# A change to a kernel

A Trainium2 kernel in raw Bass. Each change is traced through the code before it is run; then its result is given, and at the end why.

## The inputs

From the reference program:

~~~python
D_MODEL = 1024
BATCH = 1
SEQ = 512
DEPTH = 2
D_MIX = D_MODEL
N_DIRS = 2
DN_HEADS = 4
DN_DK = 128
DN_DV = 128
DN_KEY = DN_HEADS * DN_DK
DN_VAL = DN_HEADS * DN_DV
DN_CONV = 5
DN_CHUNK = 64
HY_WIDTH = D_MIX - DN_VAL
HY_ORDER = 2
HY_SHORT = 3
HY_EMB = 33
HY_FILTER_HIDDEN = 64
HY_DIRS = 2
HY_FAST_DECAY_PCT = 0.3
HY_SLOW_DECAY_PCT = 1.5
HY_DECAY_TARGET = 1e-2
D_FF = 2816
RMS_EPS = 1e-6
_O_Q = DN_KEY
_O_K = 2 * DN_KEY
_O_V = _O_K + DN_VAL
_O_Z = _O_V + DN_VAL
_O_B = _O_Z + N_DIRS * DN_HEADS
_O_A = _O_B + N_DIRS * DN_HEADS
D_IN = _O_A + 3 * HY_WIDTH
IN_SPLITS = (_O_Q, _O_K, _O_V, _O_Z, _O_B, _O_A)
N_MIXERS = 2
N_ATTN_LAYERS = (DEPTH + 1) // 2
N_POOL_LAYERS = DEPTH // 2
GRID_W = 64
EPS = 1e-6
HEAD_DIM = 64
N_HEADS = D_MODEL // HEAD_DIM
N_KV_HEADS = 4
GQA_GROUP = N_HEADS // N_KV_HEADS
Q_BLOCK = 128
ROPE_THETA = 10000.0
ROPE_PAIRS = HEAD_DIM // 4
QKV_DIM = (N_HEADS + 2 * N_KV_HEADS) * HEAD_DIM
POOL_WINDOWS = (2, 4, 8, 16)
MEM_LEN = 256
def setup_inputs(seed=0):
    out = dict(first_inputs(seed))
    for name, value in second_inputs(seed + 1).items():
        if name != "x":
            out[name + "_2"] = value
    return out
def setup_inputs(seed=0):
    import zlib
    import numpy as np
    out = dict(_drawn_inputs(seed))
    spreads = {}
    factors = {'ffn1_norm': 2.858,
     'dn_norm': 4.247,
     'hy_f_freq': 7.313,
     'hy_norm': 2.939,
     'ffn2_norm': 4.752,
     'attn_norm_2': 5.619,
     'attn_q_gain_2': 8.0,
     'attn_k_gain_2': 8.0,
     'xattn_norm_2': 7.494,
     'mem_norm_2': 5.213,
     'ffn_conv_b_2': 8.218,
     'pool_norm_2': 2.741,
     'pool_scale_2': 2.694,
     'ffn_norm_2': 3.156}
    for name, (base, spread) in spreads.items():
        noise = np.random.default_rng([zlib.crc32(name.encode()), seed]).standard_normal(out[name].shape)
        drawn = base * np.exp(spread * noise) if base else spread * noise
        out[name] = __import__('jax').numpy.asarray(drawn.astype(out[name].dtype))
    for name, factor in factors.items():
        out[name] = (out[name] * factor).astype(out[name].dtype)
    return out
~~~

## The kernel

This version passes the check below. Parts that the changes do not touch are left out, as marked.

~~~python
import math
from contextlib import ExitStack, contextmanager
import numpy as np
import concourse.bass as bass
from concourse import mybir
F32 = mybir.dt.float32
F32R = mybir.dt.float32r
ACT = mybir.ActivationFunctionType
ALU = mybir.AluOpType
AXIS = mybir.AxisListType
P = 128
T = 512
D = 1024
DEPTH = 2
KD = D // P
# ... lines 16 to 18 left out
HEADS = 4
DIRS = 2
DN_CONV = 5
# ... lines 22 to 24 left out
HY_CONV = 3
# ... lines 26 to 28 left out
A_HEADS, A_KV, A_DIM = 16, 4, 64
MEM = 256
MT = MEM // P
X_HEADS, X_DIM = 4, 256
POOL_WINDOWS = (2, 4, 8, 16)
C_FFN1, C_MIX, C_FFN2 = 0, 8, 16
C_DNCONV = 24
C_HYCONV = C_DNCONV + 12 * DN_CONV
C_HYBIAS = C_HYCONV + 12 * HY_CONV
# ... lines 38 to 41 left out
N_COLS = C_DTB + 8
# ... lines 43 to 48 left out
class Stage:
    ended = []
    def __init__(self, nc, name, settle=False):
# ... lines 52 to 58 stand in the diff
        return self
    def sem(self, what):
        if what not in self.made:
            self.made[what] = self.sems.enter_context(self.nc.semaphore(f"{self.name}_{what}"))
        return self.made[what]
    def sb(self, name, shape, dtype=F32):
        return self.ctx.enter_context(self.nc.sbuf_tensor(f"{self.name}_{name}", shape, dtype))
    def __exit__(self, *exc):
        self.block.__exit__(*exc)
        if exc[0] is None:
# ... lines 69 to 81 left out
    def free():
# ... lines 83 to 88 left out
    def sem(self, what):
        return self.stage.sem(self.prefix + what)
class Steps:
    def __init__(self, eng, sem):
        self.eng, self.sem, self.count, self.base = eng, sem, 0, 0
    def then_wait(self, ins):
        ins.then_inc(self.sem, 1)
        self.count += 1
        self.eng.wait_ge(self.sem, self.base + self.count)
    @contextmanager
    def loop(self, i, turns, per_turn):
        before, self.base, self.count = self.base + self.count, self.base + self.count + i * per_turn, 0
        yield
        assert self.count == per_turn, self.count
        self.base, self.count = before + turns * per_turn, 0
# ... lines 104 to 111 left out
UNIT = 2 * KD * P
# ... lines 113 to 116 left out
class Early:
    def __init__(self, nc, ctx, m, name, src, first, slots=(0, 1), kind=None, ahead=AHEAD):
        self.nc, self.m, self.src, self.first, self.slots, self.kind = nc, m, src, first, slots, kind
# ... lines 120 to 123 left out
    def load(self, sp, S, turns=None):
        for slot in self.slots:
            if turns is not None:
                sp.wait_ge(S.sem(f"w_split{slot}"), turns)
            sp.dma_start(self.m.w_raw[:, slot, :], self.src[self.first + slot]).then_inc(self.loaded[slot], 16)
    def load_more(self, sp, S):
        for slot in range(2):
            sp.wait_ge(S.sem("next_split"), slot + 1)
            sp.dma_start(self.m.w_raw[:, slot, :], self.src[self.first + 2 + slot]).then_inc(self.more[slot], 16)
    def split_act(self, act, S, used=None, slot=0):
        if used is not None:
            act.wait_ge(*used)
        act.wait_ge(self.loaded[slot], 16)
        self.nc.scalar.activation(self.m.w_hi[:, slot, :], self.m.w_raw[:, slot, :], ACT.Copy)\
            .then_inc(S.sem("next_hi"), 1)
    def split_dve(self, dve, S, slot=0):
        dve.wait_ge(S.sem("next_hi"), slot + 1)
        self.nc.vector.tensor_tensor(self.m.w_lo[:, slot, :], self.m.w_raw[:, slot, :],
                                     self.m.w_hi[:, slot, :].bitcast(F32), ALU.subtract)\
            .then_inc(S.sem("next_split"), 1)
    def second_act(self, act, S, used=None):
# ... lines 145 to 149 left out
    def products(self, pe, S, mean=None):
        nc, m = self.nc, self.m
        pe.wait_ge(S.sem("next_split"), 1)
        if self.kind == "pairs":
# ... lines 154 to 159 left out
            if mean is None:
                pe.wait_ge(S.sem("squares"), 1)
# ... lines 162 to 164 left out
        elif self.kind == "rows":
# ... lines 166 to 171 left out
            pe.wait_ge(S.sem("squares"), 1)
# ... lines 173 to 175 left out
        elif self.kind == "pool":
# ... lines 177 to 179 left out
            pe.wait_ge(S.sem("squares"), 1)
            token_squares_pe(nc, m, m.ssq, 0)
    def out_products(self, pe, S, slot, j, tiles=range(KD // 2, KD), start=True):
# ... lines 183 to 188 left out
class Ring:
    def __init__(self, S, m, early):
        self.raw, self.hi, self.lo, self.early = m.w_raw, m.w_hi, m.w_lo, early
        for slot in range(2):
# ... lines 193 to 195 left out
    def loads(self, sp, S, src, first, turns, base, width=UNIT):
        with sp.Fori(0, turns) as i:
            for slot in range(2):
                sp.wait_ge(S.sem(f"w_split{slot}"), i + base)
                sp.dma_start(self.raw[:, slot, 0:width], src[first + 2 * i + slot])\
                    .then_inc(S.sem(f"w_loaded{slot}"), 16)
    def begin_act(self, act, nc, S):
        act.sem_inc(S.sem("w_hi0"), 1)
        if self.early.kind is not None:
            act.sem_inc(S.sem("w_hi1"), 1)
# ... lines 206 to 208 left out
    def begin_dve(self, dve, nc, S):
        dve.sem_inc(S.sem("w_split0"), 1)
        if self.early.kind is not None:
            dve.sem_inc(S.sem("w_split1"), 1)
        else:
            self.split_dve(dve, nc, S, 1, 0)
    def split_act(self, act, nc, S, slot, turn, width=UNIT):
        act.wait_ge(S.sem(f"w_loaded{slot}"), 16 * turn)
        nc.scalar.activation(self.hi[:, slot, 0:width], self.raw[:, slot, 0:width], ACT.Copy)\
            .then_inc(S.sem(f"w_hi{slot}"), 1)
    def split_dve(self, dve, nc, S, slot, turn, width=UNIT):
        dve.wait_ge(S.sem(f"w_hi{slot}"), turn + 1)
        nc.vector.tensor_tensor(self.lo[:, slot, 0:width], self.raw[:, slot, 0:width],
                                self.hi[:, slot, 0:width].bitcast(F32), ALU.subtract)\
            .then_inc(S.sem(f"w_split{slot}"), 1)
    def tile(self, slot, n):
        return self.hi[:, slot, n * P:(n + 1) * P], self.lo[:, slot, n * P:(n + 1) * P]
def square_dve(nc, m, steps, d, done=None):
    steps.then_wait(nc.vector.tensor_tensor(m.sq[:, :], m.x[:, d, :], m.x[:, d, :], ALU.mult))
    last = nc.vector.tensor_tensor(m.ssq[:, :], m.ssq[:, :], m.sq[:, :], ALU.add)
    if done is None:
        steps.then_wait(last)
    else:
        last.then_inc(done, 1)
def mean_square(nc, m):
# ... lines 234 to 243 stand in the diff
    steps.then_wait(nc.vector.scalar_tensor_tensor(tmp, square, eps, tmp, op0=ALU.add, op1=ALU.mult))
    steps.then_wait(nc.vector.tensor_scalar(tmp, tmp, -0.5, 1.5, ALU.mult, ALU.add))
    steps.then_wait(nc.vector.tensor_tensor(y, y, tmp, ALU.mult))
def hidden_act(act, nc, m, S, d, gain):
    act.wait_ge(S.sem("x_new"), d + 1)
    nc.scalar.activation(m.h_hi[:, d, :], m.x[:, d, :], ACT.Copy, scale=gain(d)).then_inc(S.sem("next_h_hi"), 1)
# ... lines 250 to 253 left out
def residual_dve(dve, nc, m, S, steps, d, psum, scale, gain, free=None):
    xd = m.x[:, d, :]
    nc.vector.scalar_tensor_tensor(xd, psum, scale, xd, op0=ALU.mult, op1=ALU.add).then_inc(S.sem("x_new"), 1)
    dve.wait_ge(S.sem("x_new"), d + 1)
    if free is not None:
        dve.sem_inc(free, 1)
    if d < KD - 1:
        square_dve(nc, m, steps, d)
    if gain is not None:
        hidden_dve(dve, nc, m, S, d, gain)
    if d == KD - 1:
# ... lines 265 to 272 stand in the diff
                [(j, k) for j in range(2) for k in left]:
            w_hi, w_lo = ring.tile(slot, j * KD + k)
            last = product3(nc, m.bank[bank + 2 * slot + j][:, :], w_hi, w_lo, *x_tiles(k),
                            start=(k == 0 and not begun), stop=(k == left[-1]))
            if k == left[-1]:
                last.then_inc(S.sem(f"w_used{slot}" if j else f"tile_done{slot}"), 1)
        if after is not None:
            after(slot)
def free_banks(dve, S, free="pair_free"):
    for slot in range(2):
        dve.sem_inc(S.sem(f"{free}{slot}"), 1)
def out_stage(nc, m, early, name, w, first, gain, then, renorm=None):
    turns = KD // 4
    with Stage(nc, name) as S:
        ring = Ring(S, m, early)
        @S.block.sync
        def _(sp):
            if early.more is None:
                ring.loads(sp, S, w, first + 2, turns - 1, 1)
            then.load(sp, S, turns)
        @S.block.tensor
        def _(pe):
            if renorm is not None:
                mean_square(nc, m).then_inc(S.sem("mean_square"), 1)
            for i in range(turns):
                pair_pe(pe, nc, m, S, ring, i, 0, lambda k: (m.o_hi[:, k, :], m.o_lo[:, k, :]), bank=OUT_BANK,
                        first=early.kind if i == 0 else None)
            then.products(pe, S)
        @S.block.scalar
        def _(act):
            ring.begin_act(act, nc, S)
# ... lines 304 to 309 stand in the diff
                    if i + 1 < turns:
                        act.wait_ge(S.sem(f"w_used{slot}"), i + 1)
                        ring.split_act(act, nc, S, slot, i + 1)
                    elif slot == 0:
                        then.split_act(act, S, (S.sem("w_used0"), turns))
                    hidden_act(act, nc, m, S, 4 * i + 2 * slot + 1, gain)
            then.second_act(act, S, (S.sem("w_used1"), turns))
        @S.block.vector
        def _(dve):
# ... lines 319 to 323 left out
            for i in range(turns):
                for slot in range(2):
                    for j in range(2):
# ... lines 327 to 330 left out
                        dve.wait_ge(S.sem(f"w_used{slot}" if j else f"tile_done{slot}"), i + 1)
# ... lines 332 to 339 left out
def gated_ffn(nc, m, early, name, w_pair, pair_first, w_down, down_first, scale, own_gain, gain, then, inner=None):
    half = NF // 2
    half_width = half * P
    turns = NF // 2
    sevens = turns - PLAIN
    th, kh, quarter = T // 2, KD // 2, KD // 2 * P
    first, later = slice(0, th), slice(th, T)
    B11, B21, B22, T1, T4, T2, T3 = range(7)
    P1, P2, U2, U3 = range(4)
    with Stage(nc, name) as S:
        ring = Ring(S, m, early)
# ... lines 351 to 380 left out
        def _(sp):
            ring.loads(sp, S, w_pair, pair_first + 2, turns - 1, 1)
            ring.loads(sp, S, w_down, down_first, KD, turns, half_width)
            if then is not None:
                then.load(sp, S, turns + KD)
        @S.block.tensor
        def _(pe):
# ... lines 388 to 398 left out
            def seven(r):
# ... lines 400 to 411 left out
                product(last_one, T3, summed(2)).then_inc(S.sem("w_used0"), 1)
            pair_pe(pe, nc, m, S, ring, 0, 0, h_tile, first="pairs", free="banks_free")
# ... lines 414 to 419 left out
            def down(d, b, i, split=False):
                pe.wait_ge(S.sem(f"down_free{b}"), i + 1)
                for slot in range(2):
                    pe.wait_ge(S.sem(f"w_split{slot}"), d + turns + 1)
# ... lines 424 to 430 left out
                    last.then_inc(S.sem(f"w_used{slot}"), 1)
# ... lines 432 to 440 left out
        def _(pool):
            with pool.Fori(0, sevens) as r:
                pool.wait_ge(S.sem("w_used0"), r + PLAIN)
# ... lines 444 to 458 left out
        def _(act):
# ... lines 460 to 468 left out
            def split_next(slot, i, width):
                act.wait_ge(S.sem(f"w_used{slot}"), i)
                ring.split_act(act, nc, S, slot, i, width)
            def quarters(i, r):
                act.wait_ge(S.sem("w_used0"), r + PLAIN)
# ... lines 474 to 482 left out
            def inside(r, i, width):
# ... lines 484 to 486 left out
                split_next(1, i + 1, width)
# ... lines 488 to 490 left out
                act.wait_ge(S.sem(f"act_raw{f % 2}"), f // 2 + 1)
                nc.scalar.activation(a_hi[:, f, :], a_raw[:, f, :], ACT.Copy).then_inc(S.sem("act_hi"), 1)
# ... lines 493 to 500 stand in the diff
            for n in (0, 1, 3):
                nc.scalar.activation(sum_hi[:, n, :, :], sum_raw[:, n, :, :], ACT.Copy).then_inc(S.sem("sums_hi"), 1)
            for k in range(kh):
                nc.scalar.activation(sum_hi[:, 2, k, :], sum_raw[:, 2, k, :], ACT.Copy, scale=own_gain(k))\
                    .then_inc(S.sem("sums_hi"), 1)
            quarters(PLAIN - 1, 0)
            with act.Fori(0, sevens - 1) as i:
                inside(i, i + (PLAIN - 1), UNIT)
                quarters(i + PLAIN, i + 1)
            inside(sevens - 1, turns - 2, UNIT)
            split_next(0, turns, half_width)
            silu(0, turns - 1)
            for f in range(9):
                act_hi(f)
            silu(1, turns - 1)
# ... lines 516 to 521 stand in the diff
                        act.wait_ge(S.sem(f"w_used{slot}"), d + turns + 1)
                        ring.split_act(act, nc, S, slot, d + turns + 1, half_width)
                    elif slot == 0:
                        then.split_act(act, S, (S.sem("w_used0"), turns + KD))
                hidden_act(act, nc, m, S, d, gain)
                if inner is not None:
                    if d:
                        act.wait_ge(S.sem("inner_summed"), d)
                    nc.scalar.activation(inner_sq, m.x[:, d, :], ACT.Square, scale=inner(d))\
# ... lines 531 to 533 left out
        def _(dve):
            steps = Steps(dve, S.sem("dve_steps"))
            ring.begin_dve(dve, nc, S)
# ... lines 537 to 543 stand in the diff
                    .then_inc(S.sem(f"gate_scaled{slot}"), 1)
            def gated_plain(slot, i):
                dve.wait_ge(S.sem(f"gate_silu{slot}"), i + 1)
                dve.wait_ge(S.sem(f"w_used{slot}"), i + 1)
# ... lines 548 to 550 left out
                dve.sem_inc(S.sem(f"banks_free{slot}"), 1)
            def scaled(r):
                dve.wait_ge(S.sem("w_used0"), r + PLAIN + 1)
# ... lines 554 to 559 left out
                nc.vector.tensor_tensor(gate[:, :], gate[:, :], m.rb[:, :], ALU.mult).then_inc(S.sem("gate_scaled0"), 1)
# ... lines 561 to 594 left out
            def act_rest(f):
                dve.wait_ge(S.sem("act_hi"), f + 1)
# ... lines 597 to 604 stand in the diff
                                                      op0=ALU.mult, op1=ALU.add)
            last.then_inc(S.sem("sums_raw"), 1)
# ... lines 607 to 632 left out
            with dve.Fori(0, sevens - 1) as i:
                inside(i, i + (PLAIN - 1), UNIT)
                quarters(i + 1, lambda: scaled(i), lambda: gated(i))
            inside(sevens - 1, turns - 2, UNIT)
            scaled(sevens - 1)
            ring.split_dve(dve, nc, S, 0, turns, half_width)
# ... lines 639 to 641 left out
            scaled_plain(1, turns - 1)
            gated_plain(1, turns - 1)
# ... lines 644 to 649 stand in the diff
                    ring.split_dve(dve, nc, S, 0, d + turns + 1, half_width)
                else:
                    then.split_dve(dve, S)
                dve.wait_ge(S.sem("w_used1"), d + turns + 1)
                total = (gate[:, :], m.root)[b]
                nc.vector.tensor_tensor(total, m.bank[4 + b][:, :], m.rb[:, :], ALU.mult)\
                    .then_inc(S.sem(f"down_free{b}"), 1)
                dve.wait_ge(S.sem(f"down_free{b}"), d // 2 + 2)
                residual_dve(dve, nc, m, S, steps, d, total, scale, gain)
                if inner is not None:
# ... lines 660 to 669 left out
def conv_ffn(nc, m, early, name, w_pair, pair_first, w_down, down_first, scale, gain, then, conv_column):
    half = NF // 2
    half_width = half * P
    turns = NF // 2
    with Stage(nc, name) as S:
        ring = Ring(S, m, early)
# ... lines 676 to 681 left out
        def _(sp):
            ring.loads(sp, S, w_pair, pair_first + 2, turns - 1, 1)
            ring.loads(sp, S, w_down, down_first, KD, turns, half_width)
            if then is not None:
                then.load(sp, S, turns + KD)
        @S.block.tensor
        def _(pe):
            h_tile = lambda k: (m.h_hi[:, k, :], m.h_lo[:, k, :])
            pair_pe(pe, nc, m, S, ring, 0, 0, h_tile, first="pairs", free="banks_free")
# ... lines 691 to 694 left out
            with pe.Fori(0, KD // 2) as i:
                for b in range(2):
                    pe.wait_ge(S.sem(f"down_free{b}"), i + 1)
                    for slot in range(2):
                        pe.wait_ge(S.sem(f"w_split{slot}"), 2 * i + b + turns + 1)
# ... lines 700 to 707 left out
                        last.then_inc(S.sem(f"w_used{slot}"), 1)
            for slot in range(2):
                pe.wait_ge(S.sem(f"banks_free{slot}"), turns + 1)
            if then is not None:
                then.products(pe, S)
            else:
                pe.wait_ge(S.sem("squares"), 1)
                token_squares_pe(nc, m, m.ssq, 0)
        @S.block.scalar
# ... lines 717 to 724 stand in the diff
                        nc.scalar.activation(conv_s[:, j, :], gate_s[:, j, :], ACT.Identity,
                                             scale=c(1), bias=c(3)).then_inc(S.sem(f"mid_tap{slot}{j}"), 1)
# ... lines 727 to 740 stand in the diff
                        act.wait_ge(S.sem(f"w_used{slot}"), d + turns + 1)
                        ring.split_act(act, nc, S, slot, d + turns + 1, half_width)
                    elif slot == 0 and then is not None:
                        then.split_act(act, S, (S.sem("w_used0"), turns + KD))
                if gain is not None:
                    hidden_act(act, nc, m, S, d, gain)
            if then is not None:
                then.second_act(act, S, (S.sem("w_used1"), turns + KD))
        @S.block.vector
        def _(dve):
            steps = Steps(dve, S.sem("dve_steps"))
            ring.begin_dve(dve, nc, S)
            free_banks(dve, S, "banks_free")
# ... lines 754 to 763 stand in the diff
                        dve.wait_ge(S.sem("act_ready1"), i + 1)
                    for j in range(2):
                        dve.wait_ge(S.sem(f"w_used{slot}" if j else f"tile_done{slot}"), i + 1)
                        nc.vector.tensor_tensor(gate_s[:, j, :], m.bank[2 * slot + j][:, :], m.rb[:, :], ALU.mult)\
                            .then_inc(S.sem(f"scaled{slot}{j}"), 1)
                    dve.wait_ge(S.sem(f"scaled{slot}1"), i + 1)
                    dve.sem_inc(S.sem(f"banks_free{slot}"), 1)
# ... lines 771 to 779 left out
                        else:
                            steps.then_wait(last)
# ... lines 782 to 795 stand in the diff
                    ring.split_dve(dve, nc, S, 0, d + turns + 1, half_width)
                elif then is not None:
                    then.split_dve(dve, S)
                dve.wait_ge(S.sem("w_used1"), d + turns + 1)
                residual_dve(dve, nc, m, S, steps, d, m.bank[4 + b][:, :], scale, gain, S.sem(f"down_free{b}"))
                if d < KD - 1:
                    ring.split_dve(dve, nc, S, 1, d + turns + 1, half_width)
            if then is not None:
# ... lines 804 to 825 left out
def token_root_act(act, nc, m, S):
    nc.scalar.activation(m.rms[:, 0:TT], m.bank[7][:, 0:TT], ACT.Sqrt, bias=m.eps[:, 0:1]).then_inc(S.sem("rms"), 1)
# ... lines 828 to 830 left out
def rows_pe(pe, nc, m, S, ring, turn, banks, x_tile, tiles, waits=None, ahead=0):
    for slot in range(2):
        pe.wait_ge(S.sem(f"w_split{slot}"), turn + 1)
        for t, k4 in [(t, k4) for k4 in range(4) for t in range(tiles)] if slot == 0 else \
                [(t, k4) for t in range(tiles) for k4 in range(4)]:
            k = 4 * slot + k4
            if waits is not None and t == 0:
# ... lines 838 to 848 left out
def attention(nc, m, io, early, gain, out_early, then):
    scale = float(A_DIM) ** -0.5
# ... lines 851 to 864 left out
    with ExitStack() as ctx:
        o_region(nc, ctx, m, "a")
        with Stage(nc, "attn") as S:
# ... lines 868 to 904 left out
            def _(sp):
                sp.dma_start(rope[:, :, :, :], io["c_rope"]).then_inc(S.sem("tables"), 16)
                sp.dma_start(gain_qk[:, :, :, :], io["a_gain"]).then_inc(S.sem("tables"), 16)
                ring.loads(sp, S, io["w_qkv"], 2, 2, 1)
                out_early.load(sp, S, 3)
                for h in range(A_HEADS):
                    slot, loaded = h % 4, S.sem(f"q_c{h % 4}")
                    sp.wait_ge(S.sem("q_moved"), h + 1)
                    if h >= 4:
                        sp.wait_ge(S.sem("scores_t"), TT * (h - 3))
                    sp.dma_start(q_c[0:A_DIM, slot, :].bitcast(F32), q_s[0:A_DIM, h % 4, :].bitcast(F32)).then_inc(loaded, 16)
                    sp.wait_ge(S.sem("c_lo"), h + 1)
                    for part in range(2):
                        sp.dma_start(q_c[A_DIM + part:A_DIM + part + 1, slot, :].bitcast(F32),
                                     c_rows[0:TT, h % 2, part, :].bitcast(F32))\
                            .then_inc(loaded, 16)
            @S.block.tensor
            def _(pe):
# ... lines 923 to 930 left out
                def weights_of(c, slot):
                    pe.wait_ge(S.sem(f"w_split{slot}"), c + 1)
# ... lines 933 to 938 left out
                pe.wait_ge(S.sem("inverted"), 1)
# ... lines 940 to 971 left out
                def turn(h):
                    pe.wait_ge(S.sem("row_lo"), TT * 2 if h < 8 else TT * 3)
                    pe.wait_ge(S.sem("k_moved"), 2 * A_KV)
                    if h >= 1:
                        pe.wait_ge(S.sem("q_moved"), h)
                    for t in range(TT):
                        src = rot[:, h % 2, h // 2, t, :, :].rearrange("p two d -> p (two d)")
                        last = nc.tensor.matmul(m.bank[2][:, t * P:(t + 1) * P], src, ident[:, :], start=True, stop=True)
                    last.then_inc(S.sem("turned"), 1)
# ... lines 981 to 1044 left out
                    nc.scalar.activation(sqs[:, n % 2, 0:w], row_bank(c, t)[:, 0:w], ACT.Square).then_inc(S.sem("squared"), 1)
# ... lines 1046 to 1083 left out
                        act.wait_ge(S.sem("inverted"), 1)
# ... lines 1085 to 1182 left out
                nc.vector.tensor_tensor(square[:, :], outer, outer, ALU.mult).then_inc(S.sem("inverted"), 1)
                dve.wait_ge(S.sem("inverted"), 1)
# ... lines 1185 to 1192 left out
                    dve.wait_ge(S.sem("squared"), n + 1)
# ... lines 1194 to 1311 left out
def cross_attention(nc, m, io, i, early, gain, out_early, then):
    scale = float(X_DIM) ** -0.5
    mem_gain = column2(m, i, C2_MEM)
    H_T = lambda k: (m.h_hi[:, k, :], m.h_lo[:, k, :])
    with ExitStack() as ctx:
# ... lines 1317 to 1324 left out
        with Stage(nc, f"xproj{i}") as S:
# ... lines 1326 to 1343 left out
            def _(sp):
                sp.dma_start(mem[:, :, :], io["mem_t"]).then_inc(S.sem("mem_loaded"), 16)
                ring.loads(sp, S, w, first + 2, 5, 1)
                out_early.load(sp, S, 6)
                out_early.load_more(sp, S)
# ... lines 1349 to 1354 left out
            def value_bank(h, c):
                return m.bank[(0 if h == 2 else 4) + c]
# ... lines 1357 to 1363 stand in the diff
                        last = product3(nc, tile_bank(turn, slot, j)[:, 0:n], w_hi, w_lo, *x_tiles(k),
                                        start=(k == 0), stop=(k == KD - 1))
# ... lines 1366 to 1451 left out
            def _(act):
# ... lines 1453 to 1478 left out
                def split_next(turn, slot):
                    act.wait_ge(S.sem(f"tiles{slot}"), 2 * turn + 2)
                    ring.split_act(act, nc, S, slot, turn + 1)
# ... lines 1482 to 1643 left out
def pool_mixer(nc, m, io, i, early, gain, then):
    scale_column = column2(m, i, C2_SCALE)
    with Stage(nc, "pool") as S:
        for slot in range(2):
# ... lines 1648 to 1652 left out
        def _(sp):
            for g in range(groups):
                sp.dma_start(band[:, g, :, :], io["c_band"][:, g]).then_inc(S.sem(f"band{g}"), 16)
            then.load(sp, S)
        @S.block.tensor
        def _(pe):
# ... lines 1659 to 1661 left out
            def windowed(g):
                pe.wait_ge(S.sem("scaled"), TT * (g + 1))
                pe.wait_ge(S.sem(f"band{g}"), 16)
                for j in range(2):
                    d = 2 * g + j
                    if d >= 3:
                        pe.wait_ge(S.sem("x_new"), d - 2)
# ... lines 1669 to 1675 left out
            def mean_squares(tiles):
                for d in tiles:
                    pe.wait_ge(S.sem("squared"), d + 1)
                    nc.tensor.matmul(m.bank[7][:, :], m.mean[:, :], m.normed[:, d % 2, :], start=(d == 0),
                                     stop=(d == KD - 1)).then_inc(S.sem("summed"), 1)
            pe.sem_inc(S.sem("mapped"), 2)
# ... lines 1682 to 1689 left out
        def _(act):
            token_root_act(act, nc, m, S)
            act.wait_ge(S.sem("inverted"), 1)
            def scaled(g):
                act.wait_ge(S.sem("mapped"), g + 1)
                for t in range(TT):
                    nc.scalar.activation(rows[:, g, t, :], m.bank[2 * (g % 2) + t // 2][:, t % 2 * 2 * P:(t % 2 + 1) * 2 * P],
                                         ACT.Copy, scale=m.rinv[:, t:t + 1]).then_inc(S.sem("scaled"), 1)
            def finish(d):
# ... lines 1699 to 1702 left out
                nc.scalar.activation(m.normed[:, d % 2, :], m.x[:, d, :], ACT.Square).then_inc(S.sem("squared"), 1)
            scaled(0)
            scaled(1)
            for g in range(groups):
                if g + 2 < groups:
                    scaled(g + 2)
                elif g == groups - 2:
                    then.split_act(act, S, (S.sem("mapped"), groups))
# ... lines 1711 to 1713 left out
        @S.block.vector
        def _(dve):
# ... lines 1716 to 1723 stand in the diff
                nc.vector.scalar_tensor_tensor(xd, m.bank[4 + d % 3][:, :], scale_column(d), xd,
                                               op0=ALU.mult, op1=ALU.add).then_inc(S.sem("x_new"), 1)
                dve.wait_ge(S.sem("x_new"), d + 1)
                hidden_dve(dve, nc, m, S, d, gain)
                if d == KD // 2:
                    then.split_dve(dve, S)
            then.second_dve(dve, S)
SINES = (16, 20, 24)
def mixer_in(nc, m, early, io, L, qkv_t, z_t, hy_t, fold, hid, gates, taps):
    first = L * 14
    col = lambda at: m.cols[:, L * N_COLS + at:L * N_COLS + at + 1]
    with Stage(nc, f"mixin{L}") as S:
        ring = Ring(S, m, early)
# ... lines 1737 to 1752 left out
        def _(sp):
            sp.dma_start(ba[:, :], io["w_ba"][L]).then_inc(S.sem("ba_loaded"), 16)
            for dst, src in ((feats[:, :], io["c_feats"]), (w1[:, :], io["hy_f_w1"][L]), (w23[:, :], io["hy_f_w23"][L]),
                             (vec[:, :], io["hy_f_vec"][L])):
                sp.dma_start(dst, src).then_inc(S.sem("net_loaded"), 16)
            sp.dma_start(m.masks[:, :, :, :], io["c_masks"]).then_inc(S.sem("masks"), 16)
            ring.loads(sp, S, io["w_in"], first + 2, 6, 1)
            w, fade = taps
            sp.wait_ge(S.sem("w_split0"), 7)
            for dst, src in ((w[0:HID, 0, :], io["hy_f_wout"][L][0]), (w[HID:P, 0, :], io["hy_f_wout"][L][1]),
                             (w[0:HID, 1, :], io["hy_f_wout"][L][0]), (w[HID:P, 1, :], io["c_back"])):
                sp.dma_start(dst, src).then_inc(S.sem("taps_loaded"), 16)
            sp.wait_ge(S.sem("w_split1"), 7)
            sp.dma_start(fade[:, :, :], io["c_fade"]).then_inc(S.sem("taps_loaded"), 16)
            sp.wait_ge(S.sem("taps_loaded"), 80)
# ... lines 1768 to 1817 left out
        def _(act):
# ... lines 1819 to 1823 left out
            def finish(n):
                if n < 12:
                    act.wait_ge(S.sem("convolved"), n + 1)
                    nc.scalar.activation(qkv_t[:, n, :], mid[:, n % 4, :], ACT.Silu).then_inc(S.sem("qkv_out"), 1)
                    if n < 2 * HEADS:
# ... lines 1829 to 1831 left out
                        nc.scalar.activation(sqs[:, n % 4, :], qkv_t[:, n, :], ACT.Square).then_inc(S.sem("squared"), 1)
# ... lines 1833 to 1844 left out
            for n in range(28):
                turn, slot, j = n // 4, n // 2 % 2, n % 2
                if n < 12:
# ... lines 1848 to 1850 left out
                    nc.scalar.activation(mid[:, n % 4, :], raw[:, n % 2, :], ACT.Copy,
                                         scale=col(C_DNCONV + DN_CONV * n + 2)).then_inc(S.sem("mid_tap"), 1)
                elif n >= 16:
                    h = n - 16
                    act.wait_ge(S.sem("raw"), n + 1)
                    nc.scalar.activation(hy_t[:, h, :], raw[:, n % 2, :], ACT.Identity,
                                         scale=col(C_HYCONV + HY_CONV * h + 1), bias=col(C_HYBIAS + h))\
# ... lines 1858 to 2019 left out
            v.pe.wait_ge(S.sem("squared"), j + 1)
# ... lines 2021 to 2112 left out
        def over(name, shape, base, at=0):
            return nc.alloc_sbuf_tensor_at(f"hyena{L}_" + name, shape, F32, offset=base + at)
        size = 2 * TT * HY * 4
        both = over("both", [P, ORDERS, 2, TT, HY], m.o_at)
# ... lines 2117 to 2128 left out
        def _(sp):
            sp.dma_start(skip[:, :], io["hy_skip"][L]).then_inc(S.sem("skip_loaded"), 16)
            for i in range(3):
                sp.dma_start(table[:, 2048 * i:2048 * (i + 1)], io["c_dft"][:, 2048 * i:2048 * (i + 1)])\
                    .then_inc(S.sem(f"dft{i}"), 16)
        @S.block.gpsimd
        def _(pool):
            nc.gpsimd.tensor_copy(gates_back[:, :, :], hy_t[:, HYT:3 * HYT, half:T][:, :, ::-1])\
                .then_inc(S.sem("turned_back"), 1)
# ... lines 2138 to 2331 left out
def delta_rule(nc, m, L, z_t, qkv_t, hy_rows, gates, made, then):
    with Stage(nc, f"delta{L}", settle=True) as S:
        def over(name, at):
            return nc.alloc_sbuf_tensor_at(f"delta{L}_" + name, [P, HEADS, T], F32, offset=m.o_at + at)
        sqs, both = over("sqs", 0), over("both", KD * T * 4)
# ... lines 2337 to 2362 left out
        def sem(what, l):
            return S.sem(f"{what}{l}")
# ... lines 2365 to 2377 left out
        mean, rms, rinv, rtmp = (t[:, 0:2 * HEADS].rearrange("p (c h) -> p c h", h=HEADS)
# ... lines 2379 to 2391 left out
        def _(sp):
            for l in range(DIRS):
                sp.wait_ge(sem("o_done", l), LAST)
                sp.wait_ge(sem("power_made", l), power("x2", LAST))
                sp.wait_ge(sem("p1", l), TT)
            then.load(sp, S)
        @S.block.tensor
        def _(pe):
# ... lines 2400 to 2408 left out
            def turn(bank, src, stop_sem):
                for h in range(HEADS):
                    last = nc.tensor.transpose(bank[:, h * P:(h + 1) * P], src[:, h, :], m.ident[:, :])
                last.then_inc(stop_sem, 1)
            def spread(n):
# ... lines 2414 to 2450 left out
            def squares(n):
# ... lines 2452 to 2463 left out
                    pe.wait_ge(sem("squared", l), n - TT + 3)
# ... lines 2465 to 2592 left out
        def _(act):
# ... lines 2594 to 2637 left out
            def squares(n):
# ... lines 2639 to 2641 left out
                        .then_inc(sem("squared", l), 1)
# ... lines 2643 to 2656 left out
            def root(n):
# ... lines 2658 to 2897 left out
    m.eps = sb("eps", [P, 1])
    m.rms = sb("rms", [P, 16])
    m.rinv = sb("rinv", [P, 16])
    m.rtmp = sb("rtmp", [P, 16])
    m.mem_rinv = sb("mem_rinv", [P, TT])
    m.final = sb("final", [P, 2 * KD])
# ... lines 2904 to 2906 left out
    m.ssq = sb("ssq", [P, T])
    m.sq = sb("sq", [P, T])
    m.rb = sb("rb", [P, T])
    m.diag = sb("diag", [P, TT, P])
    m.root = m.diag[:, :, :].rearrange("p a b -> p (a b)")
    m.ident = sb("ident", [P, P])
    m.ones = sb("ones", [P, P])
# ... lines 2914 to 2933 left out
    m.bank = [ctx.enter_context(nc.psum_tensor(f"bank{b}", [P, T], F32)) for b in range(8)]
# ... lines 2935 to 2942 left out
def begin(nc, m, io, gain, then):
    with Stage(nc, "begin") as S:
        squares = S.sb("squares", [P, KD, T])
        pairs = S.sb("square_pairs", [P, KD // 2, T])
# ... lines 2947 to 2951 left out
        def _(sp):
            src = halves(then.src[then.first])
            sp.dma_start(m.cols[:, 0:KD], io["cols"][:, 0:KD]).then_inc(S.sem("gains"), 16)
            sp.dma_start(m.x[:, 0:2, :], io["x_t"][:, 0:2, :]).then_inc(S.sem("x_loaded0"), 16)
            sp.dma_start(raw[0], src[0]).then_inc(S.sem("w_half0"), 16)
            sp.dma_start(m.x[:, 2:4, :], io["x_t"][:, 2:4, :]).then_inc(S.sem("x_loaded1"), 16)
            sp.dma_start(raw[1], src[1]).then_inc(S.sem("w_half1"), 16)
            for k in range(4, KD, 2):
                sp.dma_start(m.x[:, k:k + 2, :], io["x_t"][:, k:k + 2, :]).then_inc(S.sem(f"x_loaded{k // 2}"), 16)
            sp.dma_start(m.w_raw[:, 1, :], then.src[then.first + 1]).then_inc(then.loaded[1], 16)
            sp.dma_start(m.cols[:, KD:], io["cols"][:, KD:]).then_inc(S.sem("consts"), 16)
            sp.dma_start(m.ident[:, :], io["c_ident"]).then_inc(S.sem("consts"), 16)
            sp.dma_start(m.final[:, :], io["c_final"]).then_inc(S.sem("consts"), 16)
            sp.wait_ge(S.sem("consts"), 48)
        @S.block.tensor
        def _(pe):
            pe.wait_ge(S.sem("mean_made"), 1)
            pe.wait_ge(S.sem("zeros"), 1)
            for _ in range(4):
                nc.tensor.matmul(m.bank[6][:, :], m.mean[:, :], m.ssq[:, :], start=True, stop=True)
            last = nc.tensor.matmul(m.bank[6][:, :], m.mean[:, :], m.ssq[:, :], start=True, stop=True)
            last.then_inc(S.sem("idle_done"), 1)
            then.products(pe, S)
        @S.block.gpsimd
        def _(pool):
            steps = Steps(pool, S.sem("pool_steps"))
            nc.gpsimd.memset(m.eps[:, :], EPS).then_inc(S.sem("eps_made"), 1)
            nc.gpsimd.memset(m.mean[:, :], 1.0 / D).then_inc(S.sem("mean_made"), 1)
            nc.gpsimd.memset(m.ones[:, :], 1.0)
            nc.gpsimd.memset(m.inv_d[:, 0:1], 1.0 / D)
# ... lines 2982 to 2998 stand in the diff
                nc.scalar.activation(m.h_hi[:, k, :], m.x[:, k, :], ACT.Copy, scale=gain(k)).then_inc(S.sem("next_h_hi"), 1)
            def square(k):
                nc.scalar.activation(squares[:, k, :], m.x[:, k, :], ACT.Square).then_inc(S.sem("squared"), 1)
# ... lines 3002 to 3017 left out
        def _(dve):
            steps = Steps(dve, S.sem("dve_steps"))
            nc.vector.memset(m.ssq[:, :], 0.0).then_inc(S.sem("zeros"), 1)
# ... lines 3021 to 3027 left out
            for k in range(2, KD):
                if k == 4:
# ... lines 3030 to 3052 stand in the diff
        def _(pe):
            pe.wait_ge(S.sem("inverse_diag"), 1)
            nc.tensor.matmul(m.bank[0][:, :], m.ones[:, :], m.root, start=True, stop=True).then_inc(S.sem("spread"), 1)
# ... lines 3056 to 3061 stand in the diff
            token_inverse_dve(dve, nc, m, S, steps)
# ... lines 3063 to 3069 stand in the diff
def mixer(nc, m, io, L, early, gain, out_early, then):
# ... lines 3071 to 3098 left out
def program(nc, io, out):
    with ExitStack() as ctx:
        m = persistent(nc, ctx)
        def early(name, w, first, slots=(0, 1), kind=None, ahead=AHEAD):
# ... lines 3103 to 3119 left out
        def conv_column(i):
            base = DEPTH * N_COLS + i * N_COLS2 + C2_CONV
# ... lines 3122 to 3204 left out
    both = range(DEPTH)
# ... lines 3206 to 3260 left out
~~~

## The check

Each version is built for the chip and then run in the instruction-level simulator with its race detector on. The run must end, and the outputs must be finite and agree with the reference within bounds. A version can fail by a data race, a semaphore race, a deadlock, NaN or inf, wrong values, a read of memory that it has not written, or a refusal by the build. The simulator fills memory that was never written with NaN and refuses most reads of bytes that still belong to an earlier tile. The race detector takes semaphore waits and drains, with what follows from them, as order. Queue order serves between TensorE's matmuls and transposes, except in the row-tile case below; on another engine it does not order a compute instruction's write after an earlier compute instruction's read, whatever the distance. It also counts as data races, when nothing orders them, two engines on one PSUM bank and 32-partition quadrant, reads included; two matmuls from different row tiles of one tiling mode into one bank and quadrant; and two Pool instructions in which different Q7 cores both read or both write the same 16 partitions, the cores being counted from each operand's start partition. A wait on an engine's compute instruction covers its earlier compute instructions. Most reads of SBUF or PSUM bytes last written under another tensor's name are refused, padding included.

## Change 1, to the kernel above

~~~diff
--- before.py
+++ after.py
@@ -52,7 +52,7 @@
         self.nc, self.name, self.settle = nc, name, settle
         self.made = {}
         self.ctx, self.sems = ExitStack(), ExitStack()
-        self.block = nc.Block()
+        self.block = nc.Block(no_gpsimd_drain=True)
     def __enter__(self):
         self.ctx.__enter__()
         self.block.__enter__()
@@ -234,10 +234,11 @@
     return nc.tensor.matmul(m.bank[7][:, :], m.mean[:, :], m.ssq[:, :], start=True, stop=True)
 def root_act(act, nc, m, S):
     nc.scalar.activation(m.root[:, :], m.bank[7][:, :], ACT.Sqrt, bias=m.eps[:, 0:1]).then_inc(S.sem("rms"), 1)
-def inverse_dve(dve, nc, m, S, steps):
+def inverse_dve(dve, nc, m, S, steps, clear=True):
     dve.wait_ge(S.sem("rms"), 1)
     refine_rsqrt(nc, steps, m.rb[:, :], m.root[:, :], m.bank[7][:, :], m.sq[:, :])
-    steps.then_wait(nc.vector.memset(m.ssq[:, :], 0.0))
+    if clear:
+        steps.then_wait(nc.vector.memset(m.ssq[:, :], 0.0))
 def refine_rsqrt(nc, steps, y, root, square, tmp, eps=EPS):
     steps.then_wait(nc.vector.reciprocal(y, root))
     steps.then_wait(nc.vector.tensor_tensor(tmp, y, y, ALU.mult))
@@ -265,8 +266,9 @@
         square_dve(nc, m, steps, d, S.sem("squares"))
 def pair_pe(pe, nc, m, S, ring, i, base, x_tiles, first=None, free="pair_free", after=None, bank=0, slots=(0, 1)):
     for slot in slots:
-        pe.wait_ge(S.sem(f"w_split{slot}"), i + base + 1)
-        pe.wait_ge(S.sem(f"{free}{slot}"), i + base + 1)
+        if first is None:
+            pe.wait_ge(S.sem(f"w_split{slot}"), i + base + 1)
+            pe.wait_ge(S.sem(f"{free}{slot}"), i + base + 1)
         begun = first == "out" or (first == "heads" and slot == 0)
         left = range(KD // 2) if first == "out" else range(HEADS_AHEAD, KD) if begun else range(KD)
         for j, k in [(j, k) for k in range(ring.early.ahead, KD) for j in range(2)] if first == "pairs" and slot == 0 else \
@@ -304,6 +306,8 @@
             if renorm is not None:
                 act.wait_ge(S.sem("mean_square"), 1)
                 root_act(act, nc, m, S)
+            else:
+                nc.scalar.preload_act_table(ACT.Sqrt)
             for i in range(turns):
                 for slot in range(2):
                     hidden_act(act, nc, m, S, 4 * i + 2 * slot, gain)
@@ -493,8 +497,8 @@
             for k in range(kh):
                 nc.scalar.activation(moved[:, k, :], m.x[:, kh + k, later], ACT.Copy, scale=own_gain(kh + k))\
                     .then_inc(S.sem("a22_made"), 1)
+            split_next(0, 1, UNIT)
             silu(0, 0)
-            split_next(0, 1, UNIT)
             silu(1, 0)
             split_next(1, 1, UNIT)
             act.wait_ge(S.sem("sums_raw"), 4)
@@ -516,6 +520,7 @@
             split_next(1, turns, half_width)
             for f in range(9, NF):
                 act_hi(f)
+            nc.scalar.preload_act_table(ACT.Sqrt)
             for d in range(KD):
                 for slot in range(2):
                     if d < KD - 1:
@@ -537,7 +542,7 @@
             free_banks(dve, S, "banks_free")
             for b in range(2):
                 dve.sem_inc(S.sem(f"down_free{b}"), 1)
-            inverse_dve(dve, nc, m, S, steps)
+            inverse_dve(dve, nc, m, S, steps, clear=False)
             def scaled_plain(slot, i):
                 dve.wait_ge(S.sem(f"tile_done{slot}"), i + 1)
                 nc.vector.tensor_tensor(gate[:, :], m.bank[2 * slot][:, :], m.rb[:, :], ALU.mult)\
@@ -597,8 +602,8 @@
                 nc.vector.tensor_tensor(a_lo[:, f, :], a_raw[:, f, :], a_hi[:, f, :].bitcast(F32), ALU.subtract)\
                     .then_inc(S.sem("act_split"), 1)
             scaled_plain(0, 0)
+            ring.split_dve(dve, nc, S, 0, 1)
             gated_plain(0, 0)
-            ring.split_dve(dve, nc, S, 0, 1)
             dve.wait_ge(S.sem("a22_made"), kh)
             for k in range(kh):
                 last = nc.vector.scalar_tensor_tensor(sum_raw[:, 0, k, :], m.x[:, k, later], own_gain(k), moved[:, k, :],
@@ -644,6 +649,7 @@
             ring.split_dve(dve, nc, S, 1, turns, half_width)
             for f in range(9, NF):
                 act_rest(f)
+            steps.then_wait(nc.vector.memset(m.ssq[:, :], 0.0))
             for d in range(KD):
                 b = d % 2
                 if d < KD - 1:
@@ -717,8 +723,11 @@
         def _(act):
             ring.begin_act(act, nc, S)
             root_act(act, nc, m, S)
-            def turn(i, next_width):
+            def turn(i, next_width, split_first=False):
                 for slot in range(2):
+                    if split_first and slot == 0:
+                        act.wait_ge(S.sem("w_used0"), i + 1)
+                        ring.split_act(act, nc, S, 0, i + 1, next_width)
                     for j in range(2):
                         act.wait_ge(S.sem(f"scaled{slot}{j}"), i + 1)
                         c = conv_column(2 * i + slot, j)
@@ -727,14 +736,17 @@
                     act.wait_ge(S.sem(f"gate_conv{slot}"), i + 1)
                     nc.scalar.activation(conv_s[:, 0, :], conv_s[:, 0, :], ACT.Silu)\
                         .then_inc(S.sem(f"gate_silu{slot}"), 1)
-                    act.wait_ge(S.sem(f"w_used{slot}"), i + 1)
-                    ring.split_act(act, nc, S, slot, i + 1, next_width)
+                    if not split_first or slot:
+                        act.wait_ge(S.sem(f"w_used{slot}"), i + 1)
+                        ring.split_act(act, nc, S, slot, i + 1, next_width)
                     act.wait_ge(S.sem(f"act_made{slot}"), i + 1)
                     nc.scalar.activation(a_hi[:, 2 * i + slot, :], gate_s[:, 0, :], ACT.Copy)\
                         .then_inc(S.sem(f"act_hi{slot}"), 1)
-            with act.Fori(0, turns - 1) as i:
-                turn(i, UNIT)
+            turn(0, UNIT, split_first=True)
+            with act.Fori(0, turns - 2) as i:
+                turn(i + 1, UNIT)
             turn(turns - 1, half_width)
+            nc.scalar.preload_act_table(ACT.Sqrt)
             for d in range(KD):
                 for slot in range(2):
                     if d < KD - 1:
@@ -754,10 +766,12 @@
             free_banks(dve, S, "act_ready")
             for b in range(2):
                 dve.sem_inc(S.sem(f"down_free{b}"), 1)
-            inverse_dve(dve, nc, m, S, steps)
-            def turn(i, next_width):
+            inverse_dve(dve, nc, m, S, steps, clear=False)
+            def turn(i, next_width, split_first=False):
                 for slot in range(2):
                     a = 2 * i + slot
+                    if split_first and slot == 0:
+                        ring.split_dve(dve, nc, S, 0, i + 1, next_width)
                     if slot:
                         dve.wait_ge(S.sem("act_ready0"), i + 2)
                     else:
@@ -782,14 +796,17 @@
                     dve.wait_ge(S.sem(f"gate_silu{slot}"), i + 1)
                     nc.vector.tensor_tensor(gate_s[:, 0, :], conv_s[:, 0, :], conv_s[:, 1, :], ALU.mult)\
                         .then_inc(S.sem(f"act_made{slot}"), 1)
-                    ring.split_dve(dve, nc, S, slot, i + 1, next_width)
+                    if not split_first or slot:
+                        ring.split_dve(dve, nc, S, slot, i + 1, next_width)
                     dve.wait_ge(S.sem(f"act_hi{slot}"), i + 1)
                     nc.vector.tensor_tensor(a_lo[:, a, :], gate_s[:, 0, :], a_hi[:, a, :].bitcast(F32),
                                             ALU.subtract).then_inc(S.sem(f"act_ready{slot}"), 1)
-            with dve.Fori(0, turns - 1) as i:
-                with steps.loop(i, turns - 1, 6):
-                    turn(i, UNIT)
+            turn(0, UNIT, split_first=True)
+            with dve.Fori(0, turns - 2) as i:
+                with steps.loop(i, turns - 2, 6):
+                    turn(i + 1, UNIT)
             turn(turns - 1, half_width)
+            steps.then_wait(nc.vector.memset(m.ssq[:, :], 0.0))
             for d in range(KD):
                 b = d % 2
                 if d < KD - 1:
@@ -1357,7 +1374,8 @@
             @S.block.tensor
             def _(pe):
                 def tiles(turn, slot, n, x_tiles, first=False):
-                    pe.wait_ge(S.sem(f"w_split{slot}"), turn + 1)
+                    if turn:
+                        pe.wait_ge(S.sem(f"w_split{slot}"), turn + 1)
                     for j, k in [(j, k) for k in range(AHEAD, KD) for j in range(2)] if first else \
                             [(j, k) for j in range(2) for k in range(KD)]:
                         w_hi, w_lo = ring.tile(slot, j * KD + k)
@@ -1716,8 +1734,8 @@
             steps = Steps(dve, S.sem("dve_steps"))
             dve.wait_ge(S.sem("rms"), 1)
             refine_rsqrt(nc, steps, m.rinv[:, 0:TT], m.rms[:, 0:TT], m.bank[7][:, 0:TT], m.rtmp[:, 0:TT])
-            nc.vector.memset(m.ssq[:, :], 0.0).then_inc(S.sem("inverted"), 1)
-            dve.wait_ge(S.sem("inverted"), 1)
+            dve.sem_inc(S.sem("inverted"), 1)
+            steps.then_wait(nc.vector.memset(m.ssq[:, :], 0.0))
             for d in range(KD):
                 xd = m.x[:, d, :]
                 dve.wait_ge(S.sem("windowed"), d + 1)
@@ -2982,17 +3000,16 @@
             nc.gpsimd.memset(m.inv_d[:, 1:2], 1.0 / P)
             nc.gpsimd.memset(m.inv_d[:, 2:3], 1.0)
             nc.gpsimd.memset(m.inv_d[:, 3:4], 0.0)
-            for k in range(3):
+            for k in range(2):
                 pool.wait_ge(S.sem("squared"), 2 * k + 2)
                 steps.then_wait(nc.gpsimd.tensor_tensor(pairs[:, k, :], squares[:, 2 * k, :], squares[:, 2 * k + 1, :],
                                                         ALU.add))
-                if k == 1:
-                    nc.gpsimd.tensor_tensor(pairs[:, 3, :], pairs[:, 0, :], pairs[:, 1, :], ALU.add)\
-                        .then_inc(S.sem("four_added"), 1)
+            nc.gpsimd.tensor_tensor(pairs[:, 2, :], pairs[:, 0, :], pairs[:, 1, :], ALU.add)\
+                .then_inc(S.sem("four_added"), 1)
         @S.block.scalar
         def _(act):
             act.wait_ge(S.sem("eps_made"), 1)
-            nc.scalar.activation(m.rtmp[:, 0:1], m.eps[:, :], ACT.Copy)
+            nc.scalar.activation(m.rtmp[:, 0:1], m.eps[:, :], ACT.Sqrt)
             def tile(k):
                 if k % 2 == 0:
                     act.wait_ge(S.sem(f"x_loaded{k // 2}"), 16)
@@ -3030,23 +3047,26 @@
                     dve.wait_ge(S.sem("second_half_hi"), 1)
                     weights_rest(1)
                 hidden_dve(dve, nc, m, S, k, gain)
-            dve.wait_ge(S.sem("squared"), KD)
             dve.wait_ge(S.sem("idle_done"), 1)
-            steps.then_wait(nc.vector.tensor_tensor(m.ssq[:, :], squares[:, 6, :], squares[:, 7, :], ALU.add))
+            for k in range(4, KD, 2):
+                dve.wait_ge(S.sem("squared"), k + 2)
+                sum_ = m.ssq[:, :] if k == 4 else m.sq[:, :]
+                steps.then_wait(nc.vector.tensor_tensor(sum_, squares[:, k, :], squares[:, k + 1, :], ALU.add))
+            steps.then_wait(nc.vector.tensor_tensor(m.ssq[:, :], m.ssq[:, :], m.sq[:, :], ALU.add))
             dve.wait_ge(S.sem("four_added"), 1)
-            steps.then_wait(nc.vector.tensor_tensor(m.ssq[:, :], m.ssq[:, :], pairs[:, 3, :], ALU.add))
-            dve.wait_ge(S.sem("pool_steps"), 3)
             nc.vector.tensor_tensor(m.ssq[:, :], m.ssq[:, :], pairs[:, 2, :], ALU.add).then_inc(S.sem("squares"), 1)
             then.second_dve(dve, S)
             dve.wait_ge(S.sem("consts"), 48)
             first = DEPTH * N_COLS + C2_MIX
             nc.vector.tensor_tensor(m.twice[:, :], m.final[:, 0:KD], m.cols[:, first:first + KD], ALU.mult)
+BESIDE = 2
 def final_norm(nc, m, name, which, out):
     with Stage(nc, name, settle=True) as S:
         @S.block.sync
         def _(sp):
-            for k in range(KD):
-                sp.wait_ge(S.sem("x_new"), k + 1)
+            own = KD - BESIDE
+            for k in [*range(own - 2), own, own - 2, own - 1, *range(own + 1, KD)]:
+                sp.wait_ge(*(S.sem("x_new"), k + 1) if k < own else (S.sem("x_beside"), k - own + 1))
                 sp.dma_start(out[:, k, :], m.x[:, k, :]).then_inc(S.sem("stored"), 16)
             sp.wait_ge(S.sem("stored"), 16 * KD)
         @S.block.tensor
@@ -3056,6 +3076,18 @@
         @S.block.scalar
         def _(act):
             token_root_act(act, nc, m, S)
+            for k in range(KD - BESIDE, KD):
+                c = which * KD + k
+                nc.scalar.activation(m.x[:, k, :], m.x[:, k, :], ACT.Copy, scale=m.final[:, c:c + 1])\
+                    .then_inc(S.sem("x_weighed"), 1)
+            act.wait_ge(S.sem("spread"), 1)
+            nc.scalar.activation(m.rb[:, :], m.bank[0][:, :], ACT.Copy).then_inc(S.sem("spread_out"), 1)
+        @S.block.gpsimd
+        def _(pool):
+            pool.wait_ge(S.sem("spread_out"), 1)
+            for k in range(KD - BESIDE, KD):
+                pool.wait_ge(S.sem("x_weighed"), k - (KD - BESIDE) + 1)
+                nc.gpsimd.tensor_tensor(m.x[:, k, :], m.x[:, k, :], m.rb[:, :], ALU.mult).then_inc(S.sem("x_beside"), 1)
         @S.block.vector
         def _(dve):
             steps = Steps(dve, S.sem("dve_steps"))
@@ -3063,7 +3095,7 @@
             nc.vector.tensor_tensor(m.diag[:, :, :], for_heads(m.ident[:, :], TT), over_heads(m.rinv[:, 0:TT], P),
                                     ALU.mult).then_inc(S.sem("inverse_diag"), 1)
             dve.wait_ge(S.sem("spread"), 1)
-            for k in range(KD):
+            for k in range(KD - BESIDE):
                 c = which * KD + k
                 nc.vector.scalar_tensor_tensor(m.x[:, k, :], m.x[:, k, :], m.final[:, c:c + 1], m.bank[0][:, :],
                                                op0=ALU.mult, op1=ALU.mult).then_inc(S.sem("x_new"), 1)
~~~

### Trace

1. Hunks in order.
- `Stage`: `nc.Block(no_gpsimd_drain=True)` for all stages.
- `inverse_dve`: the memset of `m.ssq` becomes optional.
- `pair_pe`: the waits on `w_split{slot}` and `{free}{slot}` are skipped when `first` is not None.
- `out_stage` act: `preload_act_table(ACT.Sqrt)` when there is no renorm.
- `gated_ffn` act: `split_next(0, 1)` before `silu(0, 0)`; table preload. dve: `clear=False`, `split_dve(0, 1)` before `gated_plain(0, 0)`, memset of `m.ssq` before the `d` loop.
- `conv_ffn` act and dve: turn 0 peeled with `split_first`, loop of `turns - 2`, preload, memset moved.
- `cross_attention` pe: `w_split` wait skipped for turn 0.
- `pool_mixer` dve: `inverted` raised by `sem_inc`, memset after it.
- `begin`: Pool adds two pairs into `pairs[:, 2]`; the dummy activation becomes Sqrt; DVE adds squares 4 to 7 through `m.ssq` and `m.sq`.
- `final_norm`: tiles 6 and 7 go through ACT and Pool; ACT copies `m.bank[0]` into `m.rb`; new semaphores `x_weighed`, `spread_out`, `x_beside`; stores reordered.

2. `pair_pe`, dropped waits. With `first="pairs"` both slots lose two waits at i = 0. Is slot 1 split before PE reads it? `begin_act` and `begin_dve` raise `w_hi1` and `w_split1` by a bare `sem_inc` when `early.kind is not None`, so the split was done in the previous stage (`then.second_act`, `then.second_dve`). The value 1 that was awaited came from those bare increments and from `free_banks`, all at stage start with no data behind them. The real order is the stage end. When `early.kind` is None, `out_stage` passes `first=None` and the waits remain. At i = 1 the waits ask for 2, as before. In `out_stage` the slot-0 matmuls write from `OUT_BANK`, whose value is left out; the dropped `pair_free` wait matters only if DVE's increments followed a bank read, and those lines (319 to 323) are left out.

3. `cross_attention`: turn 0 awaited `w_split{slot} >= 1`, again the bare increment if the early kind is set. The kind is chosen in lines left out. `first` starts at `AHEAD`, which indicates products begun earlier.

4. `no_gpsimd_drain`. Does Pool work cross a stage end unordered? In `begin`, `m.eps` and `m.mean` carry semaphores. `m.ones` and `m.inv_d` do not, but the later Pool add raises `four_added`, DVE waits on it, and a wait on an engine's compute instruction covers its earlier compute instructions; DVE is still drained. In `final_norm` SP waits `x_beside` up to 2. The Pool tail of `gated_ffn` and most of `Stage.__exit__` are left out. What the keyword does is not stated in the Trainium skill.

5. `gated_ffn` reorder. ACT `split_next(0, 1)` waits `w_used0 >= 1` (PE, end of slot 0 of turn 0, which now has no waits) and `w_loaded0 >= 16` (SP waits `w_split0 >= 1`, given at start). DVE runs `scaled_plain(0, 0)`, then `split_dve(0, 1)` waiting `w_hi0 >= 2`, given by that ACT copy, which needs nothing further from DVE. `silu(0, 0)` follows on `gate_scaled0`, already raised. No cycle forms. The write of `lo[:, 0]` is ordered after PE's reads through `w_used0` then `w_hi0`.

6. Moved memset. The reader of old `m.ssq` is the mean-square matmul of the previous stage (`then.products`), behind the stage end. The next writer is `square_dve` in `residual_dve`, after `steps.then_wait(memset)`. In `gated_ffn` the step count is one lower through the middle and restored before the `d` loop; `Steps` counts for itself. Whether lines left out use `m.ssq` in between cannot be seen.

7. `conv_ffn` peel. Turns run 0, then i + 1 = 1 to `turns - 2`, then `turns - 1`: every turn once. `refine_rsqrt` gives 5 steps, turn 0 adds 6 (the asserted per-turn count), so `before` = 11, loop base 11 + 6i, and afterwards 11 + 6(`turns` - 2). ACT turn 0: wait `w_used0 >= 1`, split, `w_hi0` = 2. DVE turn 0: wait `w_hi0 >= 2`, `w_split0` = 2, then `scaled00`. ACT waits for `scaled00` only after its split, so the chain advances. PE turn 1 needs `w_split0 >= 2` and `banks_free0 >= 2`, both delivered in DVE's turn 0.

8. `pool_mixer`. `dve.sem_inc(inverted)` is a bare increment, so the write of `m.rinv` must be complete before it. `refine_rsqrt` ends with `steps.then_wait(tensor_tensor(y, y, tmp))`, a wait on completion, which closes it. The memset keeps its own wait.

9. `begin`. Pool k = 0 waits `squared >= 2`, k = 1 waits 4, each with a step wait, then writes `pairs[:, 2]` = squares 0 to 3. DVE: k = 4 waits 6, writes `m.ssq` after `idle_done` (PE's reads finished); k = 6 waits 8, writes `m.sq`; they are added, then `pairs[:, 2]` after `four_added`. All eight squares enter once, provided `squared` counts in order of k as the old waits imply. `m.sq` is written before it is read. The Sqrt of `m.eps` follows `eps_made` and is finite.

10. `final_norm`, store order: `own` = 6, list [0, 1, 2, 3, 6, 4, 5, 7], waits `x_new` 1 to 4, `x_beside` 1, `x_new` 5, 6, `x_beside` 2. Eight stores give 128 = `16 * KD`. Pool's operands `m.x` and `m.rb` are in SBUF, so they are legal.

11. `final_norm`, Pool pair. Two consecutive `nc.gpsimd.tensor_tensor` both read `m.rb[:, :]`. Every operand starts at partition 0, so core k takes partitions 16k to 16k + 15 in both; no different cores meet.

12. `final_norm`, bank 0. PE writes `m.bank[0]` and raises `spread` to 1. ACT: `act.wait_ge(S.sem("spread"), 1)` then `activation(m.rb[:, :], m.bank[0][:, :], ACT.Copy)`, incrementing `spread_out`. DVE: `dve.wait_ge(S.sem("spread"), 1)` then six `scalar_tensor_tensor(..., m.bank[0][:, :])` for k = 0 to 5. Is either read ordered after the other? DVE's block is printed from the `inverse_diag` line to the loop's end and waits only on `spread`; `spread_out` is awaited by Pool alone. ACT never waits on `x_new`. Both engines are released by the same increment and read all 128 partitions of one bank, so all four quadrants. The Trainium skill, "PSUM — Partial Sum Buffer", states that two engines on one bank and quadrant at once raise a collision, a ScalarE read against a VectorE read included. The check counts this as a data race. Before the change DVE was the only reader.

13. Weighing. The bank 0 pair of step 12 is unordered on every schedule and stands wholly in printed lines. Ahead of it could come matters that rest on unseen code, such as acceptance of `no_gpsimd_drain` and `preload_act_table` by the build, undrained Pool tails, the dropped first-turn waits, uses of `m.ssq` and the order of `squared`, none of which the printed lines show to fail. The forecast is a data race: the ACT copy and the DVE multiplies reading `m.bank[0]` together in `final_norm`.

Verdict before the run: it fails with a data race (chance of passing: 5 in 100).

### Result

The version failed with a data race.

~~~text
PsumBankConflict: PSUM bank conflict (core 0): Activation READ(bank0) and the earlier DVE READ(bank0) both use PSUM bank 0, partitions 0-31, and nothing orders them: the earlier instruction is DVE instruction #3319 and engine Activation is only synchronized with DVE instructions through #3313.
Prior Instruction I-22757 : DVE TensorScalarPtr out=[dt.float32@resid_set+2560:[[4096, 128], [1, 512]]] in=[dt.float32@resid_set+2560:[[4096, 128], [1, 512]], dt.float32@final_set+13:[[16, 128], [1, 1]], dt.float32@bank0_set:[[512, 128], [1, 512]]] op0=AluOpType.mult reverse0=False op1=AluOpType.mult reverse1=False apply_transpose=False is_tensor_scalar_addr=False is_scalar_tensor_tensor=True is_tensor_tensor_scan=False negate_second_output=False  update:S[norm2_x_new]++1
Current Instruction I-22729 : ACT Activation wait:S[norm2_spread]>=1 out=[dt.float32@rb_set:[[512, 128], [1, 512]]] in=[dt.float32@bank0_set:[[512, 128], [1, 512]], 0, 1, 0] func=ActivationFunctionType.Copy  update:S[norm2_spread_out]++1
~~~

## Trying a fix

Step 12 found this: ACT I-22729 copies bank 0 knowing DVE only through #3313, while I-22757, #3319, column 13 (8 + 5), is DVE's sixth multiply. DVE must await `spread_out`, which carries `spread` and delays neither Pool nor the ACT copy.

~~~diff
--- before.py
+++ after.py
@@ -3095,5 +3095,5 @@
             nc.vector.tensor_tensor(m.diag[:, :, :], for_heads(m.ident[:, :], TT), over_heads(m.rinv[:, 0:TT], P),
                                     ALU.mult).then_inc(S.sem("inverse_diag"), 1)
-            dve.wait_ge(S.sem("spread"), 1)
+            dve.wait_ge(S.sem("spread_out"), 1)
             for k in range(KD - BESIDE):
                 c = which * KD + k
~~~

The matmul precedes `spread`, the ACT copy follows it, and all six DVE reads now follow the copy's completion, so bank 0 has one user at a time. ACT needs nothing from those multiplies, so no cycle forms, and `spread_out` keeps its single increment. The remaining risk is a fault that this report hid, in values or in left-out code; the late instruction numbers suggest that most of the program was already checked. Chance of passing: 88 in 100.

The patched version passed the check.

The run confirms that ordering the DVE reads after the ACT copy removes the conflict, and that no further fault was hidden from this check; the patched version was not run on a chip. It cures the fault and keeps all of the change except the overlap of the ACT copy with the first DVE multiplies. A second bank for one reader would be another place to mend it. The change's other hunks passed together, so none is proven alone.

## Why change 1 failed

The rule comes from the Trainium skill, "PSUM — Partial Sum Buffer": two engines on one bank and 32-partition quadrant at once collide, a ScalarE read against a VectorE read included. In the passing kernel the DVE line stood safely because DVE was the bank's only reader.

By that page a chip is harmed too: overlapping reads raise `PSUM_COLLISION` with status 1004 and mostly return wrong data (not run on a chip here).

The trace in hindsight. The forecast was right. Step 12 decided it, and it holds. Steps 2 and 3 rested on left-out lines for the early kind and the `pair_free` increments, step 4 on unseen Pool tails and on what `no_gpsimd_drain` does, step 6 on unseen uses of `m.ssq`, step 9 on the order of `squared`. The run reached the simulator, so the build accepts `no_gpsimd_drain` and `preload_act_table`. The repair touches only one wait in `final_norm`, so the patched version keeps the dropped first-turn waits and `no_gpsimd_drain=True`, which the check accepts; they were not run on a chip.

To carry over. When a change lets two engines use PSUM, for instance ScalarE and VectorE both reading one matmul result, check whether they touch the same bank and quadrant, at whatever columns, reads included, and whether a chain of waits puts one access after the other. A shared wait on the producer's semaphore orders neither reader against the other.
